# A change to a kernel

A Trainium2 kernel in raw Bass. Each change is traced through the code before it is run; then its result is given, and at the end why.

## The inputs

From the reference program:

~~~python
D_MODEL = 2048
BATCH = 1
SEQ = 512
DEPTH = 1
D_MIX = D_MODEL
WIDTH_A = D_MIX // 2
WIDTH_B = D_MIX - WIDTH_A
CHUNK = 128
HEADS_A = 8
DH_A = WIDTH_A // HEADS_A
HEADS_B = 16
DH_B = WIDTH_B // HEADS_B
Q_BLOCK = 128
EPS = 1e-6
SPLIT_SIZES = (WIDTH_A, WIDTH_A, WIDTH_A, WIDTH_B, WIDTH_B, WIDTH_B, WIDTH_B, HEADS_B)
D_IN = sum(SPLIT_SIZES)
DEPTH_2 = 2
GRID_W = 64
CTX_LEN = 256
GLA_HEADS = 4
GLA_DK = 256
GLA_DV = 256
GLA_KEY_W = GLA_HEADS * GLA_DK
GLA_VAL_W = GLA_HEADS * GLA_DV
GLA_GATE_RANK = 16
GLA_TAU = 16.0
GLA_CHUNK = 64
CONV_W = D_MODEL // 2
CONV_K = 3
POOL_W = D_MODEL
POOL_WINDOWS = (2, 4, 8, 16)
POOL_GROUP = POOL_W // len(POOL_WINDOWS)
E_SIZES = (GLA_KEY_W, GLA_VAL_W, GLA_GATE_RANK, GLA_GATE_RANK, GLA_KEY_W, GLA_VAL_W,
           CONV_W, CONV_W, CONV_W, CONV_W)
E_IN = sum(E_SIZES)
E_STATE_COLS = GLA_KEY_W + GLA_VAL_W + 2 * GLA_GATE_RANK
E_MIX = GLA_VAL_W + CONV_W
O_IN = 2 * POOL_W
LN_EPS = 1e-5
_drawn_inputs = setup_inputs
def setup_inputs(seed=0):
    out = dict(first_inputs(seed))
    for name, value in second_inputs(seed + 1).items():
        if name != "x":
            out[name + "_2"] = value
    return out
def setup_inputs(seed=0):
    import zlib
    import numpy as np
    out = dict(_drawn_inputs(seed))
    spreads = {}
    factors = {'b_ada': 4.917,
     'ln_v_b': 8.0,
     'ctx_2': 8.0,
     'c_ctx_2': 8.0,
     'b_ada_2': 6.424,
     'w_gate_f_2': 8.0,
     'b_gate_f_2': 8.0,
     'w_gate_b_2': 8.0,
     'b_gate_b_2': 8.0,
     'gla_norm_w_2': 47.913,
     'pool_scale_2': 46.305}
    for name, (base, spread) in spreads.items():
        noise = np.random.default_rng([zlib.crc32(name.encode()), seed]).standard_normal(out[name].shape)
        drawn = base * np.exp(spread * noise) if base else spread * noise
        out[name] = jnp.asarray(drawn.astype(out[name].dtype))
    for name, factor in factors.items():
        out[name] = (out[name] * factor).astype(out[name].dtype)
    return out
~~~

## The kernel

This version passes the check below. Parts that the changes do not touch are left out, as marked.

~~~python
import numpy as np
import concourse.bass as bass
from concourse import mybir
P = 128
D = 2048
S = 512
SC = 256
KT = D // P
GC = 512
NT = S // P
NTC = SC // P
EPS, LN_EPS = 1e-6, 1e-5
ALPHA = float(np.float32(4.0 ** 0.25))
TAU = 16.0
HEADS_A, HEADS_B, DH_B = 8, 16, 64
GLA_HEADS, DK = 4, 256
GRID_R, GRID_W = 8, 64
LEVELS = (64, 32, 16, 8, 4, 2, 1)
RING = 4
RAW = 4
NEG = -1.0e30
B1, E_IN = "w_in", "w_in_e_2"
def plan():
    g = []
    def add(name, w, col, n, mode, operand, kt=KT, tile0=0, tok=S, width=GC):
        for i in range(n):
            g.append(dict(name=name, i=i, n=n, w=w, col=col + GC * i, width=width, mode=mode,
                          operand=operand, kt=kt, tile0=tile0 + 4 * i if kt < KT else 0, tok=tok, part=None))
# ... lines 29 to 35 left out
    add("gb", B1, 6144, 2, "T", 0)
    add("wo1", "w_out", 0, 4, "T", 1)
    add("cr", E_IN, 2048, 1, "T", 2, tok=SC, width=P)
    add("ck", E_IN, 0, 2, "N", 2, tok=SC)
# ... lines 40 to 43 left out
    add("ev", E_IN, 1024, 2, "N", 3)
    add("beside", E_IN, 4128, 2 * GLA_HEADS, "T", 3)
    add("egb", E_IN, 3104, 2, "T", 3)
    add("wo2", "w_out_e_2", 0, 4, "T", 4)
    add("xp", "w_in_o_2", 0, 4, "T", 5)
    add("gt", "w_in_o_2", 2048, 4, "T", 5)
    for i in range(4):
        g.append(dict(name="pool", i=i, n=4, w=f"w_pool_2.{i}", col=0, width=GC, mode="T", operand=6,
                      kt=4, tile0=4 * i, tok=S, part=None))
    add("wo3", "w_out_o_2", 0, 4, "T", 7)
# ... lines 54 to 60 left out
    part = 8
    for start, count in ((first["va"], 8), (first["gb"], 5), (first["ck"], 1), (first["r"], 6),
                         (first["egb"] + 1, 8)):
        for j in range(count):
            g[start + j]["part"] = part
            part += 1
    return g, first, total
GROUPS, FIRST, CHUNKS = plan()
DVE_EVAC = ("wo1", "wo2", "wo3", "xp", "pool")
N_START = 8
VEC = {}
# ... lines 72 to 76 left out
NVEC = _at
T_ENTER, T_LOGIT, T_DIAGONAL = 2, 4, 3
T_LEVEL = [2 if n == len(LEVELS) else 1 for n in range(2 * len(LEVELS))]
T_CROSS, T_TAKEN, T_OUT = 5, 1, 2
T_HEAD = T_ENTER + T_LOGIT + T_DIAGONAL
assert T_HEAD + sum(T_LEVEL) + T_CROSS + T_TAKEN + T_OUT == 2 * KT
def first_use(operand):
    return next(n for n, x in enumerate(GROUPS) if x["operand"] == operand)
def early(n):
    if n and GROUPS[n - 1]["operand"] == GROUPS[n]["operand"] or GROUPS[n]["name"] == "cr":
        return 0
    return min(GROUPS[n]["kt"], KT - 4)
def attention_first(k):
    return FIRST[("ua", "ga")[k]]
def level_tiles(n):
    return T_HEAD + sum(T_LEVEL[:n + 1]) if n >= 0 else T_HEAD + n + 1
N_CONST = 7 * P + S
TMP = 0
AT_X_TOK, AT_START, AT_WS_RAW = 0, 8192, 16384
AT_VA, AT_K, AT_V, AT_WST, AT_BS, AT_F, AT_FQ = 2048, 6144, 10240, 14336, 15360, 16384, 16896
AT_NEGF, AT_LOGIT, AT_PT, AT_OTOK, AT_QST, AT_KST = 2048, 3072, 4096, 5120, 14336, 15360
AT_XRES, AT_SQ, AT_RSTD, AT_SUM = 2048, 4096, 8192, 12544
AT_CTOK, AT_KC, AT_VC, AT_RC, AT_WGC = 8704, 8704, 10752, 12800, 13056
AT_LAC, AT_TC, AT_STO = 0, 4096, 13056
AT_RT, AT_WG, AT_VE, AT_ST, AT_VH, AT_G, AT_E, AT_M, AT_AM, AT_R, AT_QB = (
    2048, 2560, 3072, 7168, 8192, 9216, 10240, 11264, 13312, 15360, 15872)
AT_CONV, CONV_SLOTS = 3072, 7
AT_ROWS, AT_GATE = 2048, 4352
AT_OUT = 8704
ARENA = 17408
class Build:
    def __init__(self, nc, A, out):
        self.nc, self.A, self.out = nc, A, out
        f32, f32r, u8 = mybir.dt.float32, mybir.dt.float32r, mybir.dt.uint8
        def sb(name, shape, dt=f32):
            return nc.alloc_sbuf_tensor(name, shape, dt)
# ... lines 113 to 115 left out
        self.w_raw = sb("w_raw", [P, RAW, 2, GC])
        self.w_hi = sb("w_hi", [P, RING, GC], f32r)
        self.w_lo = sb("w_lo", [P, RING, GC], f32r)
        self.a_raw = sb("a_raw", [P, 2, 2, GC])
        self.acc = sb("acc", [P, 2, 2, GC])
        self.const = sb("const", [P, N_CONST])
        self.masks = sb("masks", [P, 2 * len(LEVELS), P], u8)
        self.vec = sb("vec", [P, NVEC])
        self.mod = sb("mod", [P, 144 + 32])
# ... lines 125 to 127 left out
        self.ps = nc.alloc_psum_tensor("ps", [P, 8, GC], f32)
# ... lines 129 to 134 left out
        self.x_sp = nc.dram_tensor("x_spill", (P, KT, S), f32, kind="Internal").ap()
        self.f_sp = nc.dram_tensor("f_spill", (HEADS_B, S), f32, kind="Internal").ap()
        self.s_sp = nc.dram_tensor("state_spill", (P, GLA_HEADS, 4 * DK), f32, kind="Internal").ap()
        self.c_sp = nc.dram_tensor("conv_spill", (P, 2 * GLA_HEADS, 4 * S), f32, kind="Internal").ap()
        self.sems = {}
        self.bank_free = [self.sem("even_banks_free"), self.sem("odd_banks_free")]
        self.w_in = [self.sem(f"weights_in_{i}") for i in range(RAW)]
        self.a_in = [self.sem(f"modulation_in_{i}") for i in range(2)]
        self.start_in = [self.sem(f"start_in_{i}") for i in range(8)]
    def at(self, word, *shape):
        n = 1
        for k in shape:
            n *= k
        assert word + n <= ARENA, (word, shape)
        v = self.arena[:, word:word + n]
        if len(shape) == 2:
            v = v.rearrange("p (a b) -> p a b", a=shape[0])
        if len(shape) == 3:
            v = v.rearrange("p (a b c) -> p a b c", a=shape[0], b=shape[1])
        return v
    def sem(self, name):
        if name not in self.sems:
            self.sems[name] = self.nc.alloc_semaphore(name)
        return self.sems[name]
    def weight(self, g):
        name, _, part = g["w"].partition(".")
        w = self.A[name]
        w = w[0, int(part)] if part else w[0]
        return w.rearrange("(k p) n -> p k n", p=P)
def ordinal(n):
    return sum(x["part"] is not None for x in GROUPS[:n])
def ctx_part(part):
    return 12 <= part < 20
TMP_USERS = ("ua", "ga", "gb", "egb")
def tmp_uses(n):
    return sum(x["name"] in TMP_USERS for x in GROUPS[:n])
def sync_program(B, sp):
    A, sem, at = B.A, B.sem, B.at
    rows = B.Y[:, 15, :].rearrange("p (r c) -> p r c", c=P)
    loads = 0
    def vector(name, src):
        nonlocal loads
        k, n = VEC[name], src.shape[0]
        while n:
            r, q = divmod(k, P)
            m = min(n, P - q)
            sp.dma_start(rows[q:q + m, r, :], src[0:m, :]).then_inc(sem("rows_in"), 16)
            loads += 1
            k, n = k + m, n - m
            src = src[m:, :] if n else src
    cut = lambda a: a.rearrange("(k p) -> k p", p=P)
    vector("c", cut(A["c"][0]))
    vector("c2", cut(A["c_2"][0]))
    vector("cc", cut(A["c_ctx_2"]))
    vector("norm_g", cut(A["norm_g"][0]))
    vector("final_g", cut(A["final_g"]))
    vector("b_ada", cut(A["b_ada"][0]))
    VEC["b_ada_2"] = VEC["b_ada"] + 48
    vector("b_ada_2", A["b_ada_2"].rearrange("l (k p) -> (l k) p", p=P))
    vector("ln_g", A["ln_g_2"].rearrange("l (k p) -> (l k) p", p=P))
    vector("ln_b", A["ln_b_2"].rearrange("l (k p) -> (l k) p", p=P))
    vector("gla_w", cut(A["gla_norm_w_2"][0]))
    vector("conv", A["conv_w_2"][0].rearrange("t (k p) -> (t k) p", p=P))
    vector("pool_s", cut(A["pool_scale_2"][0]))
    assert loads == N_ROW_LOADS, loads
    sp.dma_start(B.const[:, :], A["const"]).then_inc(sem("const_in"), 16)
    ring = at(AT_START, 8, 1024)
    w_ada = A["w_ada"][0].rearrange("(k p) n -> p k n", p=P)
    for n in range(64):
        pair, kt = divmod(n, KT)
        if n >= 8:
            sp.wait_ge(sem("acc_step"), start_step(n - 8))
        sp.dma_start(ring[:, n % 8, :], w_ada[:, kt, pair * 1024:(pair + 1) * 1024]).then_inc(B.start_in[n % 8], 16)
        if n == 7:
            sp.dma_start(at(AT_X_TOK, NT, D), A["x"][0].rearrange("(n p) d -> p n d", p=P)).then_inc(sem("x_in"), 16)
            sp.dma_start(at(AT_WS_RAW, HEADS_A, P), A["w_s"][0].rearrange("h t s -> t h s")).then_inc(sem("ws_in"), 16)
            sp.dma_start(B.bf[96:112, :], A["b_f"].rearrange("o h -> h o")).then_inc(sem("bf_in"), 16)
            sp.dma_start(B.a_raw[:, :, :, :].rearrange("p a b c -> p (a b c)")[:, 0:2 * len(LEVELS) * P],
                         A["masks"]).then_inc(sem("masks_in"), 16)
    sp.wait_ge(sem("x_turned"), KT)
    sp.dma_start(B.x_sp, B.Y[:, :, :]).then_inc(sem("spilled"), 16)
    def spill_stream(m):
        sp.wait_ge(sem("scaled"), 4 * (m + 1))
        sp.dma_start(B.x_sp, B.Y[:, :, :]).then_inc(sem("spilled"), 16)
    def weights(n, m, r=0):
        g = GROUPS[n]
        slot = (g["kc"] // 2 + m) % RAW
        if g["kc"] + 2 * m >= 2 * RAW:
            sp.wait_ge(sem("lo_done"), r * 8 + (g["kc"] + 2 * m - 2 * RAW + 2))
        tiles = slice(2 * m, 2 * m + 2) if isinstance(r, int) else bass.ds(r * 8 + 2 * m, 2)
        sp.dma_start(B.w_raw[:, slot, :, 0:g["width"]],
                     B.weight(g)[:, tiles, g["col"]:g["col"] + g["width"]]).then_inc(B.w_in[slot], 16)
    def modulation(n, m):
        part, o = GROUPS[n]["part"], ordinal(n)
        if part is None:
            return
        src = A["w_ada"][0] if part < 12 else A["w_ada_2"][(part - 12) // 12]
        src = src.rearrange("(k p) n -> p k n", p=P)
        c = part % 12 * GC
        if o or m >= 2:
            sp.wait_ge(sem("part_tile"), KT * o + 2 * m - 2)
        sp.dma_start(B.a_raw[:, m % 2, :, :], src[:, 2 * m:2 * m + 2, c:c + GC]).then_inc(B.a_in[m % 2], 16)
    def stream(n, middle=None):
        pairs = GROUPS[n]["kt"] // 2
        before = n and GROUPS[n - 1]["part"] is not None
        if GROUPS[n]["part"] is None and not before and not middle and pairs == 8 and GROUPS[n]["name"] != "egb":
            with sp.Fori(0, 2) as r:
                for m in range(4):
                    weights(n, m, r)
            return
        for m in range(pairs):
            weights(n, m)
            if GROUPS[n]["name"] == "egb":
                conv_loads(GROUPS[n]["i"], m)
            if m < LAG and before and not (middle and m == 2):
                modulation(n - 1, 8 - LAG + m)
            if middle and m == 1:
                if before:
                    modulation(n - 1, 7)
                middle()
            if m >= LAG:
                modulation(n, m - LAG)
    def residual(n):
        i = GROUPS[n]["i"]
        if i == 0:
            if GROUPS[n]["name"] == "wo2":
                sp.wait_ge(sem("conv_done"), 8)
            sp.wait_ge(sem("spilled"), 16 * (1 + ("wo1", "wo2", "wo3").index(GROUPS[n]["name"])))
            sp.wait_ge(B.bank_free[(n - 1) % 2], (n - 1) // 2 + 1)
        else:
            sp.wait_ge(B.bank_free[(n - 1) % 2], (n - 1) // 2 + 1)
        sp.dma_start(at(AT_XRES, 4, S), B.x_sp[:, 4 * i:4 * i + 4, :]).then_inc(sem("residual_in"), 16)
    def attention_turn(r, k):
        g = GROUPS[attention_first(k)]
        def f_row(q, h):
            sp.wait_ge(sem("logits"), r * 16 + (32 * k + 8 * q + 4 * h + 4))
            sp.dma_start(at(AT_NEGF, 2, S)[:, h, :],
                         B.f_sp[bass.ds(r * 4 + (8 * k + 2 * q + h), 1), :].to_broadcast([P, S]))\
                .then_inc(B.sem(f"f_row_in_{h}"), 16)
        for m in range(KT // 2):
            slot = (g["kc"] // 2 + m) % RAW
            sp.wait_ge(sem("lo_done"), r * 16 + (g["kc"] + 2 * m - 2 * RAW + 2))
            sp.dma_start(B.w_raw[:, slot, :, :],
                         B.weight(g)[:, 2 * m:2 * m + 2, bass.ds(r * GC + g["col"], GC)]).then_inc(B.w_in[slot], 16)
            if m in (2, 4):
                f_row(0, m // 2 - 1)
            if m in (6, 7):
                f_row(1, m - 6)
    def state_stores():
        spill_stream(1)
        sp.wait_ge(sem("states_out"), 1)
        sp.dma_start(B.s_sp.rearrange("p h w -> p (h w)"), at(AT_STO, 1, 4096)[:, 0, :]).then_inc(sem("states_spilled"), 16)
    def head_loads(i):
        at_int = isinstance(i, int)
        gate_weights(B, sp, at(AT_WG, 2, DK), slice(0, DK) if at_int else bass.ds(i * DK, DK), sem("head_in"))
        sp.dma_start(at(AT_ST, 1, 4 * DK)[:, 0, :], B.s_sp[:, i, :] if at_int else
                     B.s_sp[:, bass.ds(i, 1), :].rearrange("p o w -> p (o w)")).then_inc(sem("head_in"), 16)
    def beside_store(k, i):
        sp.wait_ge(sem("beside_left"), i * 8 + (4 * k + 8))
        rows = B.c_sp[:, 2 * i + k, :] if isinstance(i, int) else \
            B.c_sp[:, bass.ds(i * 2 + k, 1), :].rearrange("p o w -> p (o w)")
        sp.dma_start(rows, B.a_raw[:, :, :, :].rearrange("p a b c -> p (a b c)")).then_inc(sem("beside_stored"), 16)
    def head_turn(i):
        g = GROUPS[FIRST["beside"]]
        for m in range(KT):
            slot = (g["kc"] // 2 + m) % RAW
            sp.wait_ge(sem("lo_done"), i * 32 + (g["kc"] + 2 * m - 2 * RAW + 2))
# ... lines 302 to 305 left out
            if m == 1 and isinstance(i, int):
                state_in()
            if m == 3 and not isinstance(i, int):
                sp.wait_ge(sem("o_mm"), i)
                head_loads(i)
            if m == 5 and not isinstance(i, int):
                beside_store(1, i - 1)
            if m == 12:
                beside_store(0, i)
    def state_in():
        sp.wait_ge(sem("states_spilled"), 16)
        sp.wait_ge(sem("gates_cleared"), 2)
        head_loads(0)
    def conv_loads(i, m):
        if i == 0 and m == 3:
            sp.wait_ge(sem("heads_done"), GLA_HEADS + 1)
            beside_store(1, GLA_HEADS - 1)
            sp.wait_ge(sem("beside_stored"), 16 * (2 * GLA_HEADS + 1))
        j = m - 3 if i == 0 else m + 5
        if 0 <= j < 8:
            if j >= CONV_SLOTS:
                sp.wait_ge(sem("conv_done"), j - CONV_SLOTS + 1)
            src = B.c_sp.rearrange("p (v h) (t s) -> p v (h t) s", v=4, t=4)
            sp.dma_start(at(AT_CONV, CONV_SLOTS, 4, S)[:, j % CONV_SLOTS, :, :], src[:, :, j, :])\
                .then_inc(B.sem(f"conv_in_{j}"), 16)
    middles = {FIRST["r"]: state_stores}
    sp.wait_ge(sem("masks_made"), 1)
    sp.wait_ge(sem("acc_step"), start_step(63))
    sp.dma_start(at(AT_BS, 1, HEADS_A * P)[:, 0, :],
                 A["b_s"].rearrange("o h t -> o (h t)").to_broadcast([P, HEADS_A * P])).then_inc(sem("bs_in"), 16)
    names = [x["name"] for x in GROUPS]
    for n, name in enumerate(names):
        g = GROUPS[n]
        if name == "beside":
            if g["i"] == 0:
                head_turn(0)
                with sp.Fori(1, GLA_HEADS) as i:
                    head_turn(i)
            continue
        if name in ("ua", "ga"):
            if g["i"] == 0:
                with sp.Fori(0, 2) as r:
                    attention_turn(r, name == "ga")
            continue
        stream(n, middles.get(n))
        if name == "xp" and g["i"] == 0:
            spill_stream(2)
        if name == "va" and g["i"] == 1:
            sp.wait_ge(sem("op_tile"), KT)
            for r, v in enumerate(("ln_v_g", "ln_v_b")):
                sp.dma_start(at(TMP, 2, 1024)[:, r, :], A[v].to_broadcast([P, 1024])).then_inc(sem("ln_rows_in"), 16)
        if name == "q" and g["i"] == 0:
            sp.wait_ge(sem("f_summed"), 1)
            sp.dma_start(B.f_sp, B.arena[96:112, AT_F:AT_F + S]).then_inc(sem("f_spilled"), 16)
            sp.wait_ge(sem("f_spilled"), 16)
            for b in range(NT):
                sp.dma_start(at(AT_FQ, NT, HEADS_B)[:, b, :],
                             B.f_sp[:, b * P:(b + 1) * P].rearrange("h p -> p h")).then_inc(sem("f_cols_in"), 16)
        if name in ("wo1", "wo2", "wo3"):
            residual(n)
        if name == "wo1" and g["i"] == 3:
            sp.dma_start(at(AT_CTOK, NTC, D), A["ctx_2"][0].rearrange("(n p) d -> p n d", p=P)).then_inc(sem("ctx_in"), 16)
        if name == "cr":
            sp.wait_ge(sem("gates_cleared"), 1)
            gate_weights(B, sp, at(AT_WGC, 2, 1024), slice(0, 1024), sem("ctx_gates_in"))
    for t in range(NT):
        sp.wait_ge(sem("out_rows"), t + 1)
        sp.dma_start(B.out[0, t * P:(t + 1) * P, :], at(AT_OUT, 2, D)[:, t % 2, :]).then_inc(sem(f"out_done_{t % 2}"), 16)
    for k in range(2):
        sp.wait_ge(sem(f"out_done_{k}"), 16 * NT // 2)
def gate_weights(B, sp, dst, cols, signal):
    for d, (w, b) in enumerate((("w_gate_f_2", "b_gate_f_2"), ("w_gate_b_2", "b_gate_b_2"))):
        sp.dma_start(dst[16 * d:16 * d + 16, d, :], B.A[w][0][:, cols]).then_inc(signal, 16)
        sp.dma_start(dst[32:33, d, :], B.A[b][0:1, cols]).then_inc(signal, 16)
N_ROW_LOADS = 12
LAG = 3
def start_step(n):
    pair, kt = divmod(n, KT)
    return 34 * pair + 2 + 2 * (kt + 1)
def pool_program(B, pool):
    nc, sem, at = B.nc, B.sem, B.at
    n = FIRST["wo1"]
    pool.wait_ge(B.bank_free[n % 2], n // 2 + 1)
    nc.gpsimd.memset(at(AT_WGC, 1, 2048)[0:33, 0, :], 0.0)
    nc.gpsimd.drain()
    nc.gpsimd.memset(B.arena[32:33, AT_RC:AT_RC + SC], 1.0)
    nc.gpsimd.drain()
    nc.gpsimd.memset(B.small[0:1, 95:96], 0.0).then_inc(sem("gates_cleared"), 1)
    pool.wait_ge(sem("states_out"), 1)
    nc.gpsimd.memset(at(AT_WG, 1, 512)[0:33, 0, :], 0.0)
    nc.gpsimd.drain()
    nc.gpsimd.memset(B.arena[32:33, AT_RT:AT_RT + S], 1.0)
    nc.gpsimd.drain()
    nc.gpsimd.memset(B.small[0:1, 95:96], 0.0).then_inc(sem("gates_cleared"), 1)
def scalar_program(B, act):
    nc, sem, at, ps, Y = B.nc, B.sem, B.at, B.ps, B.Y
    ACT = mybir.ActivationFunctionType
    f32 = mybir.dt.float32
    Act = nc.scalar.activation
    def high_tile(c, width):
        raw, fill = c // 2 % RAW, c // (2 * RAW)
        if c % 2 == 0:
            act.wait_ge(B.w_in[raw], 16 * (fill + 1))
        if c >= RING:
            act.wait_ge(sem("w_used"), c - RING + 1)
        Act(B.w_hi[:, c % RING, 0:width], B.w_raw[:, raw, c % 2, 0:width], ACT.Copy).then_inc(sem("hi_done"), 1)
    def step(n, t):
        c, k, width = GROUPS[n]["kc"], GROUPS[n]["kt"], GROUPS[n]["width"]
        after = GROUPS[n + 1]["width"] if n + 1 < len(GROUPS) else 0
        if t < k - 4:
            high_tile(c + 4 + t, width)
        elif after:
            high_tile(c + 4 + t, after)
    def ahead(n):
        c, k, width = GROUPS[n]["kc"], GROUPS[n]["kt"], GROUPS[n]["width"]
        after = GROUPS[n + 1]["width"] if n + 1 < len(GROUPS) else 0
        if k == KT and after == width and not early(n):
            with act.Fori(0, 2) as r:
                for t in range(c + 4, c + 12):
                    raw = t // 2 % RAW
                    if t % 2 == 0:
                        act.wait_ge(B.w_in[raw], r * 16 + 16 * (t // (2 * RAW) + 1))
                    act.wait_ge(sem("w_used"), r * 8 + (t - RING + 1))
                    Act(B.w_hi[:, t % RING, 0:width], B.w_raw[:, raw, t % 2, 0:width],
                        ACT.Copy).then_inc(sem("hi_done"), 1)
        else:
            for t in range(early(n), k):
                step(n, t)
    def conv_ahead(n):
        for t in range(KT):
            high_tile(GROUPS[n]["kc"] + 4 + t, GC)
            for j in range(8):
                if CONV_AT[j] == (GROUPS[n]["i"], t):
                    act.wait_ge(sem(f"conv_in_{j}"), 16)
                    x = at(AT_CONV, CONV_SLOTS, 4, S)[:, j % CONV_SLOTS, 3, :]
                    Act(x, x, ACT.Silu).then_inc(sem("conv_gate"), 1)
    def split_hi(operand, src, tok=S, tiles=KT, ready=None):
        if operand:
            last = max(x["kc"] + x["kt"] for x in GROUPS if x["operand"] == operand - 1)
            act.wait_ge(sem("w_used"), last)
        for t in range(tiles):
            Act(B.op_hi[:, t, 0:tok], src(t), ACT.Copy).then_inc(sem("op_high"), 1)
            if 4 <= t < 4 + early(first_use(operand)):
                step(first_use(operand), t - 4)
    def from_mod(operand, tok=S, m=None):
        def src(t):
            if m is not None and t % 4 == 0 and t < 12:
                gains(m, t // 4 + 1)
            act.wait_ge(sem("modulated"), modulated(operand) + t + 1)
            return at(TMP, 4, S)[:, t % 4, 0:tok]
        split_hi(operand, src, tok)
    def from_y(operand, first=0, tiles=KT):
        def src(t):
            return Y[:, t, :]
        split_hi(operand, src)
    def norm(m, chunks=4):
        sqr = at(AT_SQ, 2, 2048)
        for j in range(4):
            if m >= 2:
                act.wait_ge(sem("centred"), 4 * (m - 2) + j + 1)
            elif m == 1:
                n = FIRST["wo1"] + j
                act.wait_ge(B.bank_free[n % 2], n // 2 + 1)
            if m == 0:
# ... lines 470 to 485 left out
    def gains(m, j):
        gain = VEC["norm_g"] if m == 0 else VEC["final_g"] if m == 1 else VEC["ln_g"] + 16 * (m - 2)
        act.wait_ge(sem("normed"), 4 * m + j + 1)
        for t in range(4 * j, 4 * j + 4):
            scale = B.vec[:, gain + t:gain + t + 1]
            if m < 2:
                last = Act(Y[:, t, :], Y[:, t, :], ACT.Copy, scale=scale)
            else:
                b = VEC["ln_b"] + 16 * (m - 2) + t
                last = Act(Y[:, t, :], Y[:, t, :], ACT.Identity, scale=scale, bias=B.vec[:, b:b + 1])
        last.then_inc(sem("scaled"), 1)
# ... lines 497 to 505 left out
    for n, g in enumerate(GROUPS):
        name, i = g["name"], g["i"]
        if name == "beside":
            if i == 0:
                gla_scalar(B, act)
            continue
        if name in ("ua", "ga"):
            if i == 0:
                attention_scalar(B, act, name == "ga")
            continue
        if name == "egb":
            conv_ahead(n)
        else:
            ahead(n)
        bank = 4 * (n % 2)
        free = B.bank_free[n % 2]
        if name not in DVE_EVAC:
            act.wait_ge(sem("w_used"), g["kc"] + g["kt"])
        banks = ps[:, bank:bank + 4, :]
# ... lines 525 to 553 left out
        if name == "gb" and i == 1:
            act.wait_ge(sem("mixer_out"), 1)
            from_y(1)
        if name == "wo1" and i == 3:
            from_mod(2, SC)
        if name == "cr":
# ... lines 560 to 577 left out
        if name == "gt":
            Act(at(AT_GATE, KT, S)[:, 4 * i:4 * i + 4, :], banks, ACT.Silu).then_inc(free, 1)
            if i == 3:
                act.wait_ge(sem("pooled"), 4)
                from_y(6)
        if name == "egb" and i == 1:
            act.wait_ge(sem("mixer_out"), 2)
            from_y(4)
        if name == "wo2" and i == 3:
            norm(2, 1)
            from_mod(5, m=2)
        if name == "pool" and i == 3:
            act.wait_ge(sem("mixer_out"), 3)
            from_y(7)
# ... lines 592 to 600 left out
CONV_AT = [(0, 9), (0, 12), (0, 15), (1, 1), (1, 4), (1, 7), (1, 10), (1, 13)]
MOD_OPERANDS = {0: 0, 2: 16, 3: 32, 5: 48}
def modulated(operand):
    return MOD_OPERANDS[operand]
def attention_scalar(B, act, k):
    nc, sem, at, ps, Y = B.nc, B.sem, B.at, B.ps, B.Y
    ACT = mybir.ActivationFunctionType
    Act = nc.scalar.activation
    logit, p_t = at(AT_LOGIT, 2, S), at(AT_PT, 2, S)
    kc = GROUPS[attention_first(k)]["kc"]
    if not k:
        act.sem_inc(sem("p_taken"), 1)
        act.sem_inc(sem("gate_left"), 4)
    with act.Fori(0, 2) as i:
        made = 4
        def high_to(tiles):
            nonlocal made
            while made < tiles:
                c = kc + made
                if c % 2 == 0:
                    act.wait_ge(B.w_in[c // 2 % RAW], i * 32 + 16 * (c // (2 * RAW) + 1))
                act.wait_ge(sem("w_used"), i * 16 + (c - RING + 1))
                Act(B.w_hi[:, c % RING, :], B.w_raw[:, c // 2 % RAW, c % 2, :], ACT.Copy).then_inc(sem("hi_done"), 1)
                made += 1
# ... lines 625 to 651 left out
def pair_out(B, act, i, k, q):
    act.wait_ge(B.sem("o_turned"), i * 2 + (4 * k + q + 3))
    act.sem_inc(B.sem("scalar_passed"), 1)
    B.nc.scalar.activation(B.Y[:, bass.ds(i * 2 + (4 * k + q + 8), 1), :], B.ps[:, 6:7, :],
                           mybir.ActivationFunctionType.Copy).then_inc(B.sem("o_taken"), 1)
def context_scalar(B, act):
    nc, sem, at, ps = B.nc, B.sem, B.at, B.ps
    ACT = mybir.ActivationFunctionType
# ... lines 660 to 672 left out
def gla_scalar(B, act):
    nc, sem, at, ps, Y = B.nc, B.sem, B.at, B.ps, B.Y
    ACT = mybir.ActivationFunctionType
# ... lines 676 to 678 left out
    tot = B.small[:, 0:16]
    first = FIRST["beside"]
    kc = GROUPS[first]["kc"]
    nc.scalar.drain()
    act.sem_inc(sem("beside_left"), 4)
    act.sem_inc(sem("beside_stored"), 16)
    act.wait_ge(sem("part_tile"), KT * ordinal(first))
    with act.Fori(0, GLA_HEADS) as i:
        made = 4
        def high_to(tiles):
            nonlocal made
            while made < tiles:
                c = kc + made
                if c % 2 == 0:
                    act.wait_ge(B.w_in[c // 2 % RAW], i * 64 + 16 * (c // (2 * RAW) + 1))
                act.wait_ge(sem("w_used"), i * 32 + (c - RING + 1))
                Act(B.w_hi[:, c % RING, :], B.w_raw[:, c // 2 % RAW, c % 2, :], ACT.Copy).then_inc(sem("hi_done"), 1)
                made += 1
        def leave(k):
            act.wait_ge(sem("w_used"), i * 32 + (kc + KT * (k + 1)))
            act.wait_ge(sem("beside_stored"), i * 32 + 16 * (k + 1))
            out = B.a_raw[:, :, :, :].rearrange("p a b c -> p (a b) c")
            for b in range(4):
                Act(out[:, b, :], ps[:, b, :], ACT.Copy).then_inc(sem("beside_left"), 1)
# ... lines 703 to 717 left out
        Act(B.small[:, 16:32], tot, ACT.Exp, scale=1.0 / TAU).then_inc(sem("block_decays"), 1)
        for n in range(2 * len(LEVELS)):
            h, d = LEVELS[n // 2], n % 2
            act.wait_ge(sem("distances"), i * 14 + n + 1)
# ... lines 722 to 750 left out
        Act(at(AT_R, 1, S), at(AT_R, 1, S), ACT.Exp, scale=-0.5).then_inc(sem("o_deviation"), 1)
        high_to(36)
    nc.scalar.drain().then_inc(B.bank_free[(FIRST["egb"] - 1) % 2], GLA_HEADS)
    nc.scalar.drain().then_inc(B.bank_free[FIRST["egb"] % 2], GLA_HEADS)
def tensor_program(B, pe):
    nc, sem, at, ps, Y = B.nc, B.sem, B.at, B.ps, B.Y
    f32 = mybir.dt.float32
    mm = nc.tensor.matmul
    def turn(out, src, rows=P):
        return nc.tensor.transpose(out, src, B.ident[0:rows, 0:rows])
    def reduce_parts(parity, out):
        for v in range(2):
            for j in range(4):
                last = mm(out[:, 4 * v + j:4 * v + j + 1], B.acc[:, parity, v, j * P:(j + 1) * P], B.ones[:, 0:1],
                          start=True, stop=True)
        return last
    def tile_products(g, n, slot, t, taken=None, left=None):
        bank = 4 * (n % 2)
# ... lines 769 to 771 left out
        if g["mode"] == "T":
            w, tok = g["width"], g["tok"]
            for j in range((w + P - 1) // P):
                m = min(P, w - j * P)
                if left:
                    left(j)
                if j == 3 and taken is not None:
                    pe.wait_ge(sem("part_taken"), taken)
                dst = ps[0:m, bank + j, 0:tok]
# ... lines 781 to 784 left out
        else:
            for j in range(g["tok"] // P):
                if j == 3 and taken is not None:
                    pe.wait_ge(sem("part_taken"), taken)
                dst = ps[:, bank + j, :]
# ... lines 790 to 792 left out
                last = mm(dst, B.op_hi[:, k, rows], lo, start=False, stop=last_t)
        return last
    def group(n, r=None):
        g = GROUPS[n]
        c = lambda v, per: v if r is None else r * per + v
        if n >= 2:
            pe.wait_ge(B.bank_free[n % 2], c(n // 2, 1))
        pending = n >= 2 and GROUPS[n - 2]["part"] is not None
        taken = c(ordinal(n - 1), 2) if pending else None
        hook = n >= 1 and GROUPS[n - 1]["part"] is not None
        for t in range(g["kt"]):
            pe.wait_ge(sem("lo_done"), c(g["kc"] + t + 1, 32))
            pe.wait_ge(sem("op_tile"), KT * g["operand"] + g["tile0"] + t + 1)
            tile_products(g, n, (g["kc"] + t) % RING, t, taken if t == 0 else None).then_inc(sem("w_used"), 1)
            if hook and t == 5:
                o = ordinal(n)
                pe.wait_ge(sem("part_tile"), c(KT * o, 2 * KT))
                pe.wait_ge(B.bank_free[(n - 1) % 2], c((n - 1) // 2 + 1, 1))
                reduce_parts((o - 1) % 2, ps[:, 4 * ((n + 1) % 2) + 3, :]).then_inc(sem("part_summed"), 1)
    def norm_sums(m):
        if m >= 2:
            name = ("wo2", "wo3")[m - 2]
            for n in (FIRST[name] + 2, FIRST[name] + 3):
                pe.wait_ge(B.bank_free[n % 2], n // 2 + 1)
            pe.wait_ge(sem("tiles_added"), m - 1)
            for t in range(2):
                last = mm(ps[:, 3, :], B.ones, at(AT_SUM, 2, S)[:, t, :], start=t == 0, stop=t == 1)
            last.then_inc(sem("summed"), 1)
    def norm_squares(m):
        sqr = at(AT_SQ, 2, 4, S)
        for j in range(4):
            pe.wait_ge(sem("squared"), 4 * m + j + 1)
            for t in range(4):
                last = mm(ps[:, 7, :], B.ones, sqr[:, j % 2, t, :], start=j + t == 0, stop=j + t == 6)
            last.then_inc(sem("squares_summed"), 1)
# ... lines 828 to 847 left out
    for p in range(4):
        pe.wait_ge(sem("acc_step"), 34 * (p + 1))
        reduce_parts(p % 2, ps[:, 0, 8 * p:8 * p + 8]).then_inc(sem("start_summed"), 1)
    def run(first, pairs):
        beside = lambda n: [GROUPS[k]["part"] is not None for k in (n - 2, n - 1, n)]
        assert all(beside(first + 2 * k) == beside(first) for k in range(pairs))
        if pairs == 1:
            group(first)
            group(first + 1)
        else:
            with pe.Fori(0, pairs) as r:
                group(first, r)
                group(first + 1, r)
    F = FIRST
# ... lines 862 to 868 left out
    run(F["gb"], 1)
    run(F["wo1"], 1)
    run(F["wo1"] + 2, 1)
    pe.wait_ge(sem("ctx_in"), 16)
    c_tok = at(AT_CTOK, NTC, D)
# ... lines 874 to 891 left out
    gla_tensor(B, pe, tile_products)
    run(F["egb"], 1)
    run(F["wo2"], 1)
    run(F["wo2"] + 2, 1)
# ... lines 896 to 901 left out
    for i in range(4):
        group(F["pool"] + i)
    run(F["wo3"], 2)
    norm_sums(3)
# ... lines 906 to 915 left out
def mixer_tensor(B, pe):
    nc, sem, at, ps, Y = B.nc, B.sem, B.at, B.ps, B.Y
    mm = nc.tensor.matmul
    for n in (FIRST["v"], FIRST["v"] + 1):
        pe.wait_ge(B.bank_free[n % 2], n // 2 + 1)
    pe.wait_ge(sem("part_taken"), ordinal(FIRST["v"] + 1))
    pe.wait_ge(sem("value_normed"), 2)
    pe.wait_ge(sem("ws_masked"), 1)
# ... lines 924 to 934 left out
    nc, sem, at, ps = B.nc, B.sem, B.at, B.ps
# ... lines 936 to 940 left out
        def tile(t):
            pe.wait_ge(sem("lo_done"), i * 16 + (g["kc"] + t + 1))
            def left(bank):
                pe.wait_ge(sem("gate_left"), i * 4 + (8 * k + bank + 1))
            tile_products(g, 0, (g["kc"] + t) % RING, t, left=left if t == 0 else None).then_inc(sem("w_used"), 1)
        def turn_outputs(q):
            pe.wait_ge(sem("o_scaled"), i * 16 + (32 * k + 8 * q + 10))
            for b in range(NT):
                last = nc.tensor.transpose(ps[:, 6, b * P:(b + 1) * P], o_tok[:, q, b, :], B.ident)
            last.then_inc(sem("o_turned"), 1)
# ... lines 951 to 983 left out
def context_tensor(B, pe):
    nc, sem, at, ps = B.nc, B.sem, B.at, B.ps
    mm = nc.tensor.matmul
    for n in (FIRST["cv"], FIRST["cv"] + 1):
        pe.wait_ge(B.bank_free[n % 2], n // 2 + 1)
    pe.wait_ge(sem("part_taken"), ordinal(FIRST["ck"] + 1))
    pe.wait_ge(sem("ctx_gates_in"), 64)
    pe.wait_ge(sem("normed"), 8)
# ... lines 992 to 1000 left out
    for d in range(2):
        for t in range(NTC):
            for c in range(2):
                bank = 4 * d + 2 * t + c
                tri = (B.tri_gt, B.tri_lt)[d]
                other = t == d
                mm(ps[:, bank, :], tri, la[:, bank, :], start=True, stop=not other)
                last = mm(ps[:, bank, :], B.ones, la[:, 4 * d + 2 * (1 - t) + c, :], start=False, stop=True) if other else last
    nc.tensor.drain().then_inc(sem("ctx_sums"), 1)
    pe.wait_ge(sem("ctx_keys"), 1)
    keys, vc = at(AT_TC, 2, 2, 1024), at(AT_VC, NTC, 1024)
    for h in range(GLA_HEADS):
        for d in range(2):
            for a in range(2):
# ... lines 1015 to 1019 left out
def gla_tensor(B, pe, tile_products):
    nc, sem, at, ps = B.nc, B.sem, B.at, B.ps
# ... lines 1022 to 1025 left out
    primed = at(AT_G, 4, 2, P)
    for n in (FIRST["ev"], FIRST["ev"] + 1):
        pe.wait_ge(B.bank_free[n % 2], n // 2 + 1)
    pe.wait_ge(sem("part_taken"), ordinal(FIRST["ev"] + 1))
    kc = GROUPS[FIRST["beside"]]["kc"]
    with pe.Fori(0, GLA_HEADS) as i:
        used = 0
        def tiles(count):
            nonlocal used
            for _ in range(count):
                k, t = divmod(used, KT)
                g = GROUPS[FIRST["beside"] + k]
                pe.wait_ge(sem("lo_done"), i * 32 + (kc + used + 1))
                def left(bank):
                    pe.wait_ge(sem("beside_left"), i * 8 + (4 * k + bank + 1))
                tile_products(g, 0, (kc + used) % RING, t, left=left if t == 0 else None).then_inc(sem("w_used"), 1)
                used += 1
# ... lines 1043 to 1057 left out
        tiles(T_DIAGONAL)
        for n in range(2 * len(LEVELS)):
            d = n % 2
            pe.wait_ge(sem("weighted"), i * 14 + n + 1)
# ... lines 1062 to 1064 left out
            def queries(block):
                return block.rearrange("p (s t) -> p s t", t=2 * h)[:, :, (1 - d) * h:(2 - d) * h]
            for b in range(NT):
                for a in range(2):
# ... lines 1069 to 1075 left out
        for j in range(NT):
            for b in range(NT):
                if j == b:
                    continue
                for a in range(2):
                    blk = lambda x, y: x[:, a, y * P:(y + 1) * P]
# ... lines 1082 to 1107 left out
        last.then_inc(sem("o_summed"), 1)
    pe.wait_ge(sem("heads_done"), GLA_HEADS + 1)
def vector_program(B, dve):
    nc, sem, at, ps, Y = B.nc, B.sem, B.at, B.ps, B.Y
    ALU, AX = mybir.AluOpType, mybir.AxisListType
    f32 = mybir.dt.float32
    V = nc.vector
    def low_tile(c, width):
        dve.wait_ge(sem("hi_done"), c + 1)
        if c >= RING:
            dve.wait_ge(sem("w_used"), c - RING + 1)
        V.tensor_tensor(B.w_lo[:, c % RING, 0:width], B.w_raw[:, c // 2 % RAW, c % 2, 0:width],
                        B.w_hi[:, c % RING, 0:width].bitcast(f32), ALU.subtract).then_inc(sem("lo_done"), 1)
    def part_tile(n, t, r=0):
        part, o = GROUPS[n]["part"], ordinal(n)
        vectors = [(VEC["c"] if part < 12 else VEC["c2"])] + ([VEC["cc"]] if ctx_part(part) else [])
        dve.wait_ge(B.a_in[t // 2 % 2], r * 32 + 16 * (4 * o + t // 4 + 1))
        if o or t or not isinstance(r, int):
            dve.wait_ge(sem("part_tile"), r * 8 + KT * o + t)
        for v, first in enumerate(vectors):
            col = B.vec[:, first + t:first + t + 1] if isinstance(r, int) else B.vec[:, bass.ds(r * 8 + (first + t), 1)]
            sums = B.acc[:, o % 2, v, :]
            last = V.scalar_tensor_tensor(out=sums, in0=B.a_raw[:, t // 2 % 2, t % 2, :], scalar=col, in1=sums,
                                          op0=ALU.mult, op1=ALU.add)
        last.then_inc(sem("part_tile"), 1)
    def clear_sums(n):
        if GROUPS[n]["part"] is not None:
            V.memset(B.acc[:, ordinal(n) % 2, :, :], 0.0)
            V.drain()
    def step(n, t):
        g = GROUPS[n]
        after = GROUPS[n + 1]["width"] if n + 1 < len(GROUPS) else 0
        if t < g["kt"] - 4:
            low_tile(g["kc"] + 4 + t, g["width"])
        elif after:
            low_tile(g["kc"] + 4 + t, after)
        if g["part"] is not None:
            part_tile(n, t)
        if g["name"] == "egb":
            for j in range(8):
                if CONV_AT[j] == (g["i"], t):
                    conv_tile(j)
    def ahead(n):
        g = GROUPS[n]
        c, k, width, part = g["kc"], g["kt"], g["width"], g["part"]
        after = GROUPS[n + 1]["width"] if n + 1 < len(GROUPS) else 0
        if not early(n):
            clear_sums(n)
        if k == KT and after == width and not early(n) and g["name"] != "egb":
            with dve.Fori(0, 2) as r:
                for t in range(8):
# ... lines 1159 to 1161 left out
                    V.tensor_tensor(B.w_lo[:, x % RING, 0:width], B.w_raw[:, x // 2 % RAW, x % 2, 0:width],
                                    B.w_hi[:, x % RING, 0:width].bitcast(f32), ALU.subtract).then_inc(sem("lo_done"), 1)
                    if part is not None:
                        part_tile(n, t, r)
        else:
            for t in range(early(n), k):
                step(n, t)
        if n and GROUPS[n - 1]["part"] is not None:
            take_part(GROUPS[n - 1]["part"], ps[:, 4 * ((n + 1) % 2) + 3, :], ordinal(n))
    def conv_tile(j):
        dve.wait_ge(sem(f"conv_in_{j}"), 16)
# ... lines 1173 to 1188 left out
    def take_part(part, bank, count):
        dve.wait_ge(sem("part_summed"), count)
        put_part(part, bank[:, 0:4], 4 * part)
        if ctx_part(part):
            put_part(part, bank[:, 4:8], 144 + 4 * (part - 12))
        V.drain().then_inc(sem("part_taken"), 1)
    def put_part(part, sums, col):
        bias = B.vec[:, VEC["b_ada"] + 4 * part:VEC["b_ada"] + 4 * part + 4]
        V.tensor_tensor(B.mod[:, col:col + 4], sums, bias, ALU.add)
        if part % 12 // 4 == 1:
            V.drain()
            V.tensor_scalar(B.mod[:, col:col + 4], B.mod[:, col:col + 4], 1.0, None, ALU.add)
    def split_lo(t, src, tok=S, signal=True):
        V.tensor_tensor(B.op_lo[:, t, 0:tok], src, B.op_hi[:, t, 0:tok].bitcast(f32), ALU.subtract)\
            .then_inc(sem("op_tile"), 1)
    def last_use(operand):
        return max(x["kc"] + x["kt"] for x in GROUPS if x["operand"] == operand)
    def modulate(operand, shift, scale, src, tok=S, ready=None):
        if operand:
            dve.wait_ge(sem("w_used"), last_use(operand - 1))
# ... lines 1209 to 1213 left out
        for t in range(KT + 2):
            if t < KT:
                if t >= 4:
                    dve.wait_ge(sem("op_tile"), KT * operand + t - 3)
                if ready:
                    ready(t)
                V.tensor_scalar(buf[:, t % 4, 0:tok], src(t), B.mod[:, scale + t:scale + t + 1],
                                B.mod[:, shift + t:shift + t + 1], ALU.mult, ALU.add).then_inc(sem("modulated"), 1)
            if t >= 2:
# ... lines 1223 to 1228 left out
    def split_y(operand):
        V.drain().then_inc(sem("mixer_out" if operand != 6 else "pooled_all"), 1)
        dve.wait_ge(sem("w_used"), last_use(operand - 1))
        n = first_use(operand)
        clear_sums(n)
        for t in range(KT):
            dve.wait_ge(sem("op_high"), KT * operand + t + 1)
            split_lo(t, Y[:, t, :])
            if 4 <= t < 4 + early(n):
                step(n, t - 4)
# ... lines 1239 to 1254 left out
    def norm_chunk(j):
        y = Y[:, 4 * j:4 * j + 4, :]
        V.tensor_tensor(y, y, at(AT_RSTD, 1, S).to_broadcast([P, 4, S]), ALU.mult).then_inc(sem("normed"), 1)
    V.memset(B.small[:, :], 0.0)
    ring = at(AT_START, 8, 1024)
# ... lines 1260 to 1277 left out
    V.tensor_copy(B.masks[:, :, :].rearrange("p l c -> p (l c)"),
                  B.a_raw[:, :, :, :].rearrange("p a b c -> p (a b c)")[:, 0:2 * len(LEVELS) * P])\
        .then_inc(sem("masks_made"), 1)
    dve.wait_ge(sem("start_summed"), 4)
    V.tensor_tensor(B.mod[:, 0:32], ps[:, 0, 0:32], B.vec[:, VEC["b_ada"]:VEC["b_ada"] + 32], ALU.add)
# ... lines 1283 to 1288 left out
    def scaled(m):
        def ready(t):
            if t % 4 == 0:
                if m != 1 and t < 12:
                    norm_chunk(t // 4 + 1)
                dve.wait_ge(sem("scaled"), 4 * m + t // 4 + 1)
        return ready
    y_tile = lambda t: Y[:, t, :]
    for c in range(4):
        low_tile(c, GC)
    modulate(0, 0, 16, y_tile, ready=scaled(0))
    for n, g in enumerate(GROUPS):
        name, i = g["name"], g["i"]
        if name == "beside":
            if i == 0:
                gla_vector(B, dve)
            continue
        if name in ("ua", "ga"):
            if i == 0:
                attention_vector(B, dve, name == "ga")
            continue
        ahead(n)
        bank = 4 * (n % 2)
# ... lines 1312 to 1317 left out
        if name == "f":
            for k in range(FIRST["va"], FIRST["va"] + 2):
                dve.wait_ge(B.bank_free[k % 2], k // 2 + 1)
            stats = B.small[:, 16:16 + 48].rearrange("p (a s) -> p a s", s=12)
# ... lines 1322 to 1367 left out
        if name in TMP_USERS:
# ... lines 1369 to 1374 left out
            if name == "gb" and i == 1:
                split_y(1)
            if name == "egb" and i == 1:
                split_y(4)
        if name in ("wo1", "wo2", "wo3"):
            k = ("wo1", "wo2", "wo3").index(name)
            dve.wait_ge(sem("residual_in"), 16 * (4 * k + i + 1))
            gate = 48 * k + 32
# ... lines 1383 to 1392 left out
            if k:
# ... lines 1394 to 1401 left out
                if i == 3:
                    V.drain().then_inc(sem("tiles_added"), 1)
            if name == "wo1" and i == 3:
                def turned(t):
                    dve.wait_ge(sem("ctx_turned"), t + 1)
# ... lines 1407 to 1421 left out
        if name == "gt" and i == 3:
            split_y(6)
        if name == "pool":
            if i == 0:
                m = FIRST["gt"] + 3
                for k in (m - 1, m):
                    dve.wait_ge(B.bank_free[k % 2], k // 2 + 1)
# ... lines 1429 to 1436 left out
def attention_vector(B, dve, k):
    nc, sem, at, ps, Y = B.nc, B.sem, B.at, B.ps, B.Y
    ALU, AX = mybir.AluOpType, mybir.AxisListType
    V = nc.vector
    logit, neg_f, f_col, o_tok = at(AT_LOGIT, 2, S), at(AT_NEGF, 2, S), at(AT_FQ, NT, HEADS_B), at(AT_OTOK, 2, NT, P)
    kc = GROUPS[attention_first(k)]["kc"]
    if not k:
        dve.wait_ge(sem("f_cols_in"), 64)
        dve.sem_inc(sem("score_slots"), 2)
        dve.sem_inc(sem("o_scaled"), 2)
    with dve.Fori(0, 2) as i:
        made = 4
        def low_to(tiles):
            nonlocal made
            while made < tiles:
                c = kc + made
                dve.wait_ge(sem("hi_done"), i * 16 + (c + 1))
                dve.wait_ge(sem("w_used"), i * 16 + (c - RING + 1))
                V.tensor_tensor(B.w_lo[:, c % RING, :], B.w_raw[:, c // 2 % RAW, c % 2, :],
                                B.w_hi[:, c % RING, :].bitcast(mybir.dt.float32), ALU.subtract)\
                    .then_inc(sem("lo_done"), 1)
                made += 1
        for u in range(18):
            if u < 16:
# ... lines 1461 to 1466 left out
                L = logit[:, u % 2, 0:w]
# ... lines 1468 to 1494 left out
def context_vector(B, dve):
    nc, sem, at, ps = B.nc, B.sem, B.at, B.ps
    ALU = mybir.AluOpType
    V = nc.vector
# ... lines 1499 to 1504 left out
    dve.wait_ge(sem("ctx_decays"), 1)
    for n in (FIRST["ck"], FIRST["ck"] + 1):
        dve.wait_ge(B.bank_free[n % 2], n // 2 + 1)
    kv = at(AT_TC, 2, 2 * 1024)
# ... lines 1509 to 1511 left out
def gla_vector(B, dve):
    nc, sem, at, ps, Y = B.nc, B.sem, B.at, B.ps, B.Y
    ALU = mybir.AluOpType
    V = nc.vector
# ... lines 1516 to 1524 left out
    with dve.Fori(0, GLA_HEADS) as i:
        made = 4
        def low_to(tiles):
            nonlocal made
            while made < tiles:
                c = kc + made
                dve.wait_ge(sem("hi_done"), i * 32 + (c + 1))
                dve.wait_ge(sem("w_used"), i * 32 + (c - RING + 1))
                V.tensor_tensor(B.w_lo[:, c % RING, :], B.w_raw[:, c // 2 % RAW, c % 2, :],
                                B.w_hi[:, c % RING, :].bitcast(mybir.dt.float32), ALU.subtract)\
                    .then_inc(sem("lo_done"), 1)
                made += 1
# ... lines 1537 to 1555 left out
        def distance(n):
            h, d = LEVELS[n // 2], n % 2
            x = (G, E)[d].rearrange("p a (s t) -> p (a s) t", t=2 * h)
            m = M[:, d, :, :].rearrange("p a (s t) -> p (a s) t", t=2 * h)
            if n >= 2:
                dve.wait_ge(sem("level_scores"), i * 14 + n - 1)
            V.tensor_tensor(m, x, x[:, :, h:h + 1].to_broadcast([P, 2 * S // (2 * h), 2 * h]), ALU.subtract)\
                .then_inc(sem("distances"), 1)
        def take(n):
            h, d = LEVELS[n // 2], n % 2
            dve.wait_ge(sem("level_scores"), i * 14 + n + 1)
            if n:
                dve.wait_ge(sem("level_taken"), i * 14 + n)
            dve.sem_inc(sem("vector_passed"), 1)
            V.copy_predicated(am_diag, B.masks[:, n:n + 1, :].to_broadcast([P, NT, P]),
                              ps[:, 5 + n % 3, :].rearrange("p (b t) -> p b t", t=P)).then_inc(sem("level_taken"), 1)
# ... lines 1572 to 1619 left out
        R = at(AT_R, S)
# ... lines 1621 to 1628 left out
def pool_vector(B, dve, i, banks, free):
    nc, sem, at, Y = B.nc, B.sem, B.at, B.Y
    ALU = mybir.AluOpType
    V = nc.vector
# ... lines 1633 to 1655 left out
def model_kernel(nc, A, out):
    B = Build(nc, A, out)
    with nc.Block() as block:
        @block.sync
        def _(sp):
            with nc.allow_non_contiguous_dma(reason="columns of small tables"):
                sync_program(B, sp)
        @block.gpsimd
        def _(pool):
            pool_program(B, pool)
        @block.scalar
        def _(act):
            scalar_program(B, act)
        @block.vector
        def _(dve):
            vector_program(B, dve)
        @block.tensor
        def _(pe):
            tensor_program(B, pe)
# ... lines 1675 to 1687 left out
_INS = ["x", "c", "norm_g", "w_ada", "b_ada", "w_in", "ln_v_g", "ln_v_b", "w_s", "b_s", "b_f", "w_out", "final_g",
# ... lines 1689 to 1691 left out
def kernel(**inputs):
# ... lines 1693 to 1697 left out
    A, feeds = {}, {}
    for name, a in arrays.items():
        feeds[f"in_{name}"] = a
        A[name] = nc.dram_tensor(f"in_{name}", a.shape, mybir.dt.from_np(a.dtype), kind="ExternalInput").ap()
    out = nc.dram_tensor("out_0", (1, S, D), mybir.dt.float32, kind="ExternalOutput").ap()
# ... lines 1703 to 1705 left out
~~~

## The check

Each version is built for the chip and then run in the instruction-level simulator with its race detector on. The run must end, and the outputs must be finite and agree with the reference within bounds. A version can fail by a data race, a semaphore race, a deadlock, NaN or inf, wrong values, a read of memory that it has not written, or a refusal by the build. The simulator fills memory that was never written with NaN and refuses most reads of bytes that still belong to an earlier tile.

## Change 1, to the kernel above

~~~diff
--- before.py
+++ after.py
@@ -224,20 +224,9 @@
         tiles = slice(2 * m, 2 * m + 2) if isinstance(r, int) else bass.ds(r * 8 + 2 * m, 2)
         sp.dma_start(B.w_raw[:, slot, :, 0:g["width"]],
                      B.weight(g)[:, tiles, g["col"]:g["col"] + g["width"]]).then_inc(B.w_in[slot], 16)
-    def modulation(n, m):
-        part, o = GROUPS[n]["part"], ordinal(n)
-        if part is None:
-            return
-        src = A["w_ada"][0] if part < 12 else A["w_ada_2"][(part - 12) // 12]
-        src = src.rearrange("(k p) n -> p k n", p=P)
-        c = part % 12 * GC
-        if o or m >= 2:
-            sp.wait_ge(sem("part_tile"), KT * o + 2 * m - 2)
-        sp.dma_start(B.a_raw[:, m % 2, :, :], src[:, 2 * m:2 * m + 2, c:c + GC]).then_inc(B.a_in[m % 2], 16)
     def stream(n, middle=None):
         pairs = GROUPS[n]["kt"] // 2
-        before = n and GROUPS[n - 1]["part"] is not None
-        if GROUPS[n]["part"] is None and not before and not middle and pairs == 8 and GROUPS[n]["name"] != "egb":
+        if n and not middle and pairs == 8 and GROUPS[n]["name"] != "egb":
             with sp.Fori(0, 2) as r:
                 for m in range(4):
                     weights(n, m, r)
@@ -246,14 +235,8 @@
             weights(n, m)
             if GROUPS[n]["name"] == "egb":
                 conv_loads(GROUPS[n]["i"], m)
-            if m < LAG and before and not (middle and m == 2):
-                modulation(n - 1, 8 - LAG + m)
             if middle and m == 1:
-                if before:
-                    modulation(n - 1, 7)
                 middle()
-            if m >= LAG:
-                modulation(n, m - LAG)
     def residual(n):
         i = GROUPS[n]["i"]
         if i == 0:
@@ -382,21 +365,39 @@
 def start_step(n):
     pair, kt = divmod(n, KT)
     return 34 * pair + 2 + 2 * (kt + 1)
+def part_loads(B, pool, groups):
+    for n in groups:
+        part, o = GROUPS[n]["part"], ordinal(n)
+        if part is None:
+            continue
+        src = B.A["w_ada"][0] if part < 12 else B.A["w_ada_2"][(part - 12) // 12]
+        src = src.rearrange("(k p) n -> p k n", p=P)
+        c = part % 12 * GC
+        for m in range(KT // 2):
+            if o or m >= 2:
+                pool.wait_ge(B.sem("part_tile"), KT * o + 2 * m - 2)
+            B.nc.gpsimd.dma_start(B.a_raw[:, m % 2, :, :], src[:, 2 * m:2 * m + 2, c:c + GC]).then_inc(B.a_in[m % 2], 16)
 def pool_program(B, pool):
     nc, sem, at = B.nc, B.sem, B.at
     n = FIRST["wo1"]
+    pool.wait_ge(sem("masks_made"), 1)
+    part_loads(B, pool, range(FIRST["wo1"] + 1))
     pool.wait_ge(B.bank_free[n % 2], n // 2 + 1)
     nc.gpsimd.memset(at(AT_WGC, 1, 2048)[0:33, 0, :], 0.0)
     nc.gpsimd.drain()
     nc.gpsimd.memset(B.arena[32:33, AT_RC:AT_RC + SC], 1.0)
     nc.gpsimd.drain()
     nc.gpsimd.memset(B.small[0:1, 95:96], 0.0).then_inc(sem("gates_cleared"), 1)
+    part_loads(B, pool, range(FIRST["wo1"] + 1, FIRST["r"]))
     pool.wait_ge(sem("states_out"), 1)
     nc.gpsimd.memset(at(AT_WG, 1, 512)[0:33, 0, :], 0.0)
     nc.gpsimd.drain()
     nc.gpsimd.memset(B.arena[32:33, AT_RT:AT_RT + S], 1.0)
     nc.gpsimd.drain()
     nc.gpsimd.memset(B.small[0:1, 95:96], 0.0).then_inc(sem("gates_cleared"), 1)
+    part_loads(B, pool, range(FIRST["r"], FIRST["beside"]))
+    pool.wait_ge(sem("beside_stored"), 16 * (2 * GLA_HEADS + 1))
+    part_loads(B, pool, range(FIRST["beside"], len(GROUPS)))
 def scalar_program(B, act):
     nc, sem, at, ps, Y = B.nc, B.sem, B.at, B.ps, B.Y
     ACT = mybir.ActivationFunctionType
~~~

### Trace

1. The diff, hunk by hunk.
   - `modulation` is removed from `sync_program`. It loaded `a_raw[:, m % 2]`, signalled `a_in[m % 2]` and waited on `part_tile`.
   - `stream` now uses the two-trip `Fori` for every 16-tile group except n = 0, a group with a middle, and `egb`.
   - The unrolled branch loses its modulation calls.
   - A new `part_loads` issues the same loads with `nc.gpsimd.dma_start`.
   - `pool_program` gains a wait on `masks_made`, four `part_loads` ranges and a wait on `beside_stored` at 16*9 = 144.

2. Does the wider `Fori` load the right weights? `weights(n, m, r)` waits `lo_done` at `r * 8 + (kc + 2m - 6)`.
   - For n = 1, kc = 16: r = 0, m = 0 waits 10, so tiles 8 and 9, the previous users of slot 0, are split. r = 0, m = 3 waits 16.
   - r = 1, m = 0 waits 18, so tiles 16 and 17 are done before slot 0 is refilled. r = 1, m = 3 waits 24.
   - Slot `(kc//2 + m) % 4` repeats after four pairs, and `bass.ds(r * 8 + 2 * m, 2)` gives tile pairs 0 to 7.
   - n = 0 would need its first four pairs without a wait, and it stays unrolled. Pool groups have pairs = 2 and also stay unrolled.
   - The low part reads the high part, so `lo_done` covers both readers of `w_raw`.

3. Are the slots of `a_raw` reused safely? The wait is `KT * o + 2 * m - 2`.
   - o = 0: m = 0 and 1 go unguarded, m = 2 waits 2 and m = 7 waits 12.
   - o = 1: m = 0 waits 14, which is the end of old pair 6 in slot 0. m = 1 waits 16, which is the end of old pair 7 in slot 1. m = 7 waits 28.
   - DVE's wait is `16 * (4 * o + t // 4 + 1)` on `a_in[t // 2 % 2]`. Each group raises each semaphore four times, and pair m + 2 is issued only after pair m was consumed, so two loads never share a count.

4. The first two loads overwrite the mask bytes, 14*128 = 1792 words of a 2048-word buffer. `pool.wait_ge(sem("masks_made"), 1)` follows the vector copy that reads them. SP's other start wait, `acc_step`, concerned the arena ring and not `a_raw`.

5. Can Pool's new order block itself?
   - Loads through `wo1` group 0 precede the wait on that group's `bank_free`. DVE evacuates the group after `ahead(n)`, whose part tiles need those loads, so including that group is required, and it is included.
   - Its last wait is `KT * o + 12`, which DVE meets from earlier pairs.
   - The later `wo1` loads follow the memsets and `gates_cleared` 1, and nothing before them asks for parts of `wo1` 1.

6. The `r` loads now follow Pool's wait on `states_out`. In the old stream, `state_stores` ran at m == 1 and waited on `states_out`, while modulation of `r` began at m == 3. The producers therefore never needed those loads. `ck` loads are issued before it, and `state_in` still waits for `gates_cleared` 2, so the second memset is still published to its users.

7. The `beside` phase borrows `a_raw` on ScalarE.
   - Entry: `act.wait_ge(sem("part_tile"), KT * ordinal(first))` proves all earlier part loads landed and were read.
   - Exit: `beside_stored` starts at 16 by `act.sem_inc` and gets eight stores of 16, so 144 means all of them. The eighth store is issued in `conv_loads` at m == 3 of `egb` 0, which has no part. The first later load, for `egb` 1, follows Pool's wait for 144. No wrong count is possible, since only the full total satisfies it.

8. Which SP waits disappeared? Only those on `part_tile`. `residual` keeps `spilled` and `bank_free`; the row loads keep `op_tile`; the f store keeps `f_summed`; the context load follows `residual(n)`. No printed SP transfer depended on `part_tile` for its own bytes.

9. Is the load legal on the new queue? Shapes are [128, 2, 512] on both sides, fp32 to fp32, with contiguous 2 KiB rows and partitions in dim 0. There is no PSUM and no transpose.
   - A DMA from GpSimd is, by the Trainium skill's account, software-generated: Q7 cores write descriptors into rings held in an SBUF carveout, 16 KiB per partition, leaving about 208 KiB. Before this change no line printed here issued a DMA from GpSimd.

10. Does the allocation leave that carveout? Bytes per partition:
   - arena 17408*4 = 69632.
   - `Y`, `op_hi` and `op_lo`, by their uses `[:, t, 0:512]` with 16 tiles: 3*32768 = 98304, sum 167936.
   - `w_raw` 16384, `w_hi` and `w_lo` 8192 each, sum 200704.
   - `a_raw` and `acc` 8192 each, sum 217088.
   - `const` 1408*4 = 5632, `masks` 1792, `mod` 704, sum 225216, before `vec`, `small` and `bf`.
   - The kernel exceeds the second by over 12 KB, so at most about 4 KB is left for descriptor rings.
   - The passing kernel must therefore have been built with the scratch cut down. How is not visible, as `kernel` is partly left out.

11. What does this do to the new DMAs? Each moves 256 runs of 2 KiB, so at least 256 descriptor pairs, and 28 groups times 8 gives 224 such DMAs. Their rings have lost most or all of their home. The skill lists too many descriptors for the carveout as a failure on the Pool queue. Whether the builder refuses, or lowers these fixed transfers without rings, is not settled by the printed lines.

12. Weighing. The semaphore arithmetic closes throughout; the tightest new hand-over, the return of `a_raw` after `beside`, is closed by the 144 wait. The one open fault is a software-generated DMA in a kernel that spent its descriptor scratch, and it would be met first, at the build. The forecast leans narrowly to a refusal by the build; a pass remains nearly as likely, if the builder needs no scratch for these transfers.

Verdict before the run: the build refuses it (chance of passing: 46 in 100).

### Result

The version passed the check. It also gave the right result on a Trainium2 chip.

## Why change 1 passed

A near version failed with a data race:

~~~text
RaceCondition: Single-core race (core 0)
WRITE(w_raw) without proper synchronization with prior op WRITE(w_raw) that updates weights_in_0 to 16, but this WRITE only waited on weights_in_0 >= 0. Both are SDMA packets (numbered per (queue, engine) ring, over the whole run, in the order their producers registered them): prior is packets on HWDGE queue of SP (qSPDynamicHW) engines 0,1,2,3,4,5,6,7,8,9,10,11,12,13,14,15 (#83 on engine 0); current is packets on HWDGE queue of SP (qSPDynamicHW) engines 0,1,2,3,4,5,6,7,8,9,10,11,12,13,14,15 (#87 on engine 0): same ring (engine 0), but no packet from #83 up to (not including) #87 carries DMB o [cut]
[cut]
~~~

From that version to this one:

~~~diff
--- before.py
+++ after.py
@@ -227,5 +227,5 @@
     def stream(n, middle=None):
         pairs = GROUPS[n]["kt"] // 2
-        if not middle and pairs == 8 and GROUPS[n]["name"] != "egb":
+        if n and not middle and pairs == 8 and GROUPS[n]["name"] != "egb":
             with sp.Fori(0, 2) as r:
                 for m in range(4):
~~~

The place that could most easily break is `stream`'s wider loop, because `weights` skips its guard when `g["kc"] + 2 * m >= 2 * RAW` is false. That test ignores `r`. For n = 0, kc = 0 and m runs 0 to 3, so kc + 2m is at most 6, below 8: no `lo_done` wait is emitted, on the second trip either. Trip 1 would refill slot 0 while trip 0's load into it may still be in flight.

The near version, without `n and`, did this. Its message reports a WRITE of `w_raw` against a prior WRITE that brings `weights_in_0` to 16, while the later one "only waited on weights_in_0 >= 0". Both are on SP's queue, packets #83 and #87: four apart, matching four slots.

`if n and not middle and pairs == 8` keeps group 0 unrolled, where m = 4 gives 8 and waits `lo_done` 2. From n = 1, kc is at least 16, so every trip waits. The rule comes from the code and the message; the Trainium skill agrees that two DMAs on one queue are not ordered in completion.

The moved loads hold too: Pool waits `masks_made`, then `part_tile`, then `beside_stored` at 144.

The trace in hindsight. Step 10 led the forecast astray: "The kernel exceeds the second by over 12 KB". Its sum is right as far as the printed uses go, but going over 208 KiB matters only if the builder reserves the full scratch, and step 10 itself noted that the passing kernel was already allocated at that size. The change allocates nothing, so the printed totals alone could not become a new refusal. Step 11 rightly said that the printed lines do not settle whether the build denies these DMAs ring space; step 12 then leaned on a denial without a printed line for it. The build and the chip run show otherwise; how the rings were placed is not shown. The skill's carveout figure is not refuted by this.

Step 11's "28 groups" is right (8+5+1+6+8), as is 224 loads.

Step 2 found the deciding fact, that n = 0 "would need its first four pairs without a wait, and it stays unrolled". Steps 3, 4 and 7 close the `a_raw` hand-overs correctly. The verdict should have rested on these.

To carry over. When an unrolled load stream is folded into a loop, check whether a build-time test that omits a wait for the first ring fill also omits it on the later trips. Do not forecast a refusal for space from allocation totals alone when the change leaves them as they were; where it adds DMAs on GpSimd, the space for their descriptor rings is a separate question.
